# A change to a kernel

A Trainium2 kernel in raw Bass. Each change is traced through the code before it is run; then its result is given, and at the end why.

## The inputs

From the reference program:

~~~python
D_MODEL = 1024
BATCH = 1
SEQ = 1024
DEPTH = 1
ML_WIDTH = D_MODEL // 2
ML_HEADS = 4
ML_HEAD_DIM = ML_WIDTH // ML_HEADS
ML_CHUNK = 128
G_WIDTH = D_MODEL // 4
G_HEADS = 4
G_HEAD_DIM = G_WIDTH // G_HEADS
G_CHUNK = 128
C_WIDTH = D_MODEL // 4
C_GROUPS = 4
CONV_WIDTH = 31
MIX_WIDTH = ML_WIDTH + G_WIDTH + C_WIDTH
P_IN = 4 * ML_WIDTH + 2 * ML_HEADS + 2 * G_WIDTH + 2 * C_WIDTH
N_EXPERTS = 16
N_GROUPS = 4
EXPERTS_PER_GROUP = N_EXPERTS // N_GROUPS
TOP_K = 2
D_EXPERT = D_MODEL // 2
DEEPNORM_ALPHA = (2.0 * DEPTH) ** 0.25
DEEPNORM_BETA = (8.0 * DEPTH) ** -0.25
LN_EPS = 1e-5
kernel_name = "hybrid_mlstm_gmlp_conv_groupmoe_deepnorm"
~~~

The reference program's inputs, by name, type and shape:

~~~text
x: float32 [1, 1024, 1024]
w_in: float32 [1, 1024, 3080]
b_in: float32 [1, 3080]
mlstm_norm_w: float32 [1, 512]
gmlp_norm_w: float32 [1, 256]
gmlp_norm_b: float32 [1, 256]
gmlp_ws: float32 [1, 4, 128, 128]
gmlp_bs: float32 [1, 4, 128]
conv_w: float32 [1, 31, 256]
conv_b: float32 [1, 256]
conv_norm_w: float32 [1, 256]
conv_norm_b: float32 [1, 256]
w_out: float32 [1, 1024, 1024]
ln1_w: float32 [1, 1024]
ln1_b: float32 [1, 1024]
router_w: float32 [1024, 16]
router_b: float32 [16]
w_gate: float32 [1, 16, 1024, 512]
w_up: float32 [1, 16, 1024, 512]
w_down: float32 [1, 16, 512, 1024]
ln2_w: float32 [1, 1024]
ln2_b: float32 [1, 1024]
~~~

## The kernel

This version passes the check below. Parts that the changes do not touch are left out, as marked.

~~~python
from contextlib import ExitStack
import concourse.bass as bass
import numpy as np
from concourse import mybir
F32 = mybir.dt.float32
F32R = mybir.dt.float32r
I32 = mybir.dt.int32
BF16 = mybir.dt.bfloat16
ALU = mybir.AluOpType
AF = mybir.ActivationFunctionType
AX = mybir.AxisListType
P = 128
D = 1024
SEQ = 1024
KC = D // P
T = SEQ // P
# ... lines 17 to 23 left out
NE = 16
# ... lines 25 to 28 left out
ALPHA = 2.0 ** 0.25
LN_EPS = 1e-5
ML_EPS = 1e-6
# ... lines 32 to 49 stand in the diff
    def plus(self, d):
        n = self.n + d
        return Chunk(self.c + d, n, self.r + (n // 2 - self.n // 2))
def chunk_steps(eng, step, own=None):
# ... lines 54 to 68 left out
class Links:
    def __init__(self, eng, sem, name):
        self.eng, self.sem, self.n = eng, sem, 0
# ... lines 72 to 74 left out
    def done(self, ins):
        self.n += 1
        ins.then_inc(self.sem, 1)
        return self.base + self.n
    def link(self, ins):
        self.eng.wait_ge(self.sem, self.done(ins))
# ... lines 81 to 85 left out
def hybrid_kernel(nc, x, w_in, b_in, mlstm_norm_w, gmlp_norm_w, gmlp_norm_b, gmlp_ws, gmlp_bs,
# ... lines 87 to 89 left out
    with ctx:
        def sb(name, shape, dt=F32):
            return ctx.enter_context(nc.sbuf_tensor(name, shape, dt))
        def sem(name):
            return ctx.enter_context(nc.semaphore(name))
        def dram(name, shape, dt=F32):
            return nc.dram_tensor(name, shape, dt, kind="Internal").ap()
        x_tiles = x[0].rearrange("(t p) n -> t p n", p=P)
        out_tiles = out[0].rearrange("(t p) n -> t p n", p=P)
        win_v = w_in[0].rearrange("(p k) n -> p k n", k=KC)
        wout_v = w_out[0].rearrange("(k p) n -> k p n", p=P)
        gate_v = w_gate[0].rearrange("e (p k) n -> e p k n", k=KC)
        up_v = w_up[0].rearrange("e (p k) n -> e p k n", k=KC)
        down_v = w_down[0].rearrange("e (a p f) n -> e p a f n", a=2, p=P)
        k_dram = dram("k_scratch", (SEQ, MLW))
        v_dram = dram("v_scratch", (SEQ, MLW))
        og_dram = dram("og_scratch", (SEQ, MLW))
# ... lines 107 to 114 stand in the diff
        xT = WR[:, 0:16384].rearrange("p (h k n) -> p h k n", h=2, k=KC)
        wc = WR[:, 16384:24576].rearrange("p (h k n) -> p h k n", h=2, k=KC)
        wo = xT
        wg = wc
        wu = WR[:, 0:8192].rearrange("p (h k n) -> p h k n", h=2, k=KC)
        wd = WR[:, 8192:16384].rearrange("p (h k n) -> p h k n", h=2, k=FC)
        arena = sb("arena", [P, 12352 + 2048])
        stage = arena[:, 0:12288].rearrange("p (s n) -> p s n", s=UNITS)
        cpad = arena[:, 8192:8192 + 2 * 1056].rearrange("p (f n) -> p f n", f=2)
# ... lines 124 to 128 left out
        used = {"a": 0, "b": 0, "c": 0, "d": 0}
        def at(phase, *shape):
            n = int(np.prod(shape))
            o = used[phase]
            used[phase] = o + n
            assert used[phase] <= NF, (phase, used[phase])
            v = work[:, o:o + n]
            if len(shape) == 2:
                v = v.rearrange("p (a b) -> p a b", a=shape[0])
            elif len(shape) == 3:
                v = v.rearrange("p (a b c) -> p a b c", a=shape[0], b=shape[1])
            return v
        ident = sb("ident", [P, P])
        tri = sb("tri", [P, P])
        ones = sb("ones", [P, P])
        small = sb("small", [P, SMALL])
        small_used = [0]
        def sm(*shape):
            n = int(np.prod(shape))
            o = small_used[0]
            small_used[0] = o + n
            assert o + n <= SMALL, o + n
            v = small[:, o:o + n]
            if len(shape) == 2:
                v = v.rearrange("p (a b) -> p a b", a=shape[0])
            elif len(shape) == 3:
                v = v.rearrange("p (a b c) -> p a b c", a=shape[0], b=shape[1])
            return v
# ... lines 157 to 166 left out
        gatew = sm(2, T)
        st_a = sm(T, 6)
        mv_a = sm(T, 2)
        rs_a = sm(T)
        st_b = sm(HEADS, 6)
        mv_b = sm(HEADS, 2)
        rs_b = sm(HEADS)
        den = sm(HEADS)
        st_c = sm(2, 6)
        mv_c = sm(2)
# ... lines 177 to 192 stand in the diff
        mlw = at("a", MLW)
        gnw = at("a", 2, GW)
        wsT = at("a", HEADS, P)
# ... lines 196 to 227 left out
        x1s, x1T = rows[:, 1], rows[:, 2]
# ... lines 229 to 231 left out
        mx = at("c", T)
        whole = arena[:, 12352:14400].bitcast(BF16)
        hot_lo = whole[:, 0:2 * T * P].rearrange("p (i n) -> p i n", n=P)
        hot_hi = whole[:, 2 * T * P:2 * T * (P + 64)].rearrange("p (i n) -> p i n", n=64)
# ... lines 236 to 243 left out
        partf = at("c", 2, 2, T)
        hot_tile = at("c", 2 * T, 32)
# ... lines 246 to 257 stand in the diff
        def by_rows(v):
            return v.partition_broadcast(P)
        bias_loads = [(b_tm[:, i, 0:w], by_rows(b_in[0, c:c + w])) for i, (c, w) in
                       enumerate(((C_GATE, 2 * HEADS + GW), (C_GV, GW), (C_K, MLW), (C_V, MLW), (C_O, MLW)))]
# ... lines 262 to 271 left out
        st_full = [sem(f"stage{i}_loaded") for i in range(UNITS)]
        small_in, bias_in = sem("small_loaded"), sem("first_bias_loaded")
        made = sem("constants_made")
        xt_ready, xt_hi, xt_lo = sem("x_transposed"), sem("x_hi"), sem("x_lo")
        w_hi, w_lo, w_free = sem("weights_hi"), sem("weights_lo"), sem("weights_used")
        proj_done, proj_read = sem("projected"), sem("projection_read")
        act_done = sem("projection_activated")
        og_ready = sem("output_gate_ready")
        ev_out = [sem(f"spill{i}_stored") for i in range(4)]
        dve_own, act_own = sem("dve_own"), sem("act_own")
        ws_ready, ws_read = sem("ws_transposed"), sem("ws_copied")
        gv_stats, gv_rstd, z_ready, z_mixed, hb_ready, hb_out = (
            sem(n) for n in ("gv_stats", "gv_rstd", "z_ready", "z_mixed", "hb_ready", "hb_stored"))
        g_ln, g_logf, g_sums, g_u, g_uT, g_cm, g_back, g_m, g_bc, g_w, g_we, g_wk, g_nmT, g_nm, nm_out = (
            sem(n) for n in ("gate_log", "logf_ready", "gate_sums", "gate_u", "gate_u_transposed",
                             "cummax_ready", "cummax_back", "m_ready", "m_broadcast", "gate_args", "gate_weights",
                             "state_weights", "negM_transposed", "negM_rows", "negM_stored"))
        cv_sum, cv_mid, cv_sq, cv_var, cv_rstd, cv_norm, cv_done = (
            sem(n) for n in ("conv_sums", "conv_centred", "conv_squares", "conv_variance", "conv_rstd",
# ... lines 291 to 297 stand in the diff
            sem(n) for n in ("k_transposed", "kT_copied", "negM_masked", "decays_ready", "scores_ready",
                             "weighted_scores_ready", "numerators_ready", "inter_scaled", "numerators_summed",
                             "weighted_v_ready", "state_products_ready", "state_updated"))
        h_stats, h_std, ha_ready, hT_ps, xr_hi, xr_lo, y_half = (
            sem(n) for n in ("head_stats", "head_deviation", "ha_ready", "h_transposed", "h_hi", "h_lo", "out_projected"))
# ... lines 303 to 321 stand in the diff
            eng.wait_ge(signal, count)
            eng.sem_inc(waits_passed, 1)
# ... lines 324 to 348 left out
        def each_tile(eng, regs, body, own=None):
            g_reg, low, high = (eng.alloc_register(f"{regs}_{n}") for n in ("tile", "counts", "later_counts"))
            eng.reg_mov(g_reg, 0)
            for i, reg in enumerate((low, high)):
                eng.reg_mov(reg, eng.value_load(ntiles[0:1, i:i + 1], min_val=0, max_val=WORD))
            if own:
                own.settle()
            def one(e, last, more):
                if own:
                    own.settle()
                body(e, eng.snap(g_reg, min_val=0, max_val=TILES_MAX - 1), last, more)
                if own:
                    own.settle()
                eng.reg_add(g_reg, g_reg, 1)
            def expert(e, more):
                extra = eng.snap(eng.snap(low) & (T - 1), min_val=0, max_val=T - 1)
                eng.reg_mov(low, (eng.snap(low) >> 3) + ((eng.snap(high) & (T - 1)) << 21))
                eng.reg_mov(high, eng.snap(high) >> 3)
                with eng.If(extra > 0):
                    with eng.Fori(0, extra):
                        one(e, False, more)
                one(e, True, more)
            with eng.Fori(0, NE - 1) as i:
                expert(eng.snap(i, min_val=0, max_val=NE - 2), True)
            expert(NE - 1, False)
            if own:
                own.settle()
            return eng.snap(g_reg, min_val=NE, max_val=TILES_MAX)
        def load_unit(sp, e, u):
            sp.dma_start(unit_slot(u), unit_source(e, u)).then_inc(st_full[u], 16)
        def sp_experts(sp):
            sp.wait_ge(hT_ps, T)
# ... lines 381 to 387 stand in the diff
                e = sp.snap(i, min_val=1, max_val=NE - 1)
# ... lines 389 to 420 stand in the diff
                    pool.wait_ge(xe_in, 16 * j)
                pool.tensor_copy(tok1, tok[:, bass.ds(j, 1)]).then_inc(idx_ready, 1)
                if not first:
                    pool.wait_ge(xeT_ps, j)
                if first:
                    pool.wait_ge(idx_ready, 1)
                else:
# ... lines 428 to 457 stand in the diff
            flat = disp.rearrange("p t e -> p (t e)")
            pe.matmul(bank(0)[:, 0:n], stri, flat, start=True, stop=False)
# ... lines 460 to 478 left out
            def body(e, g, last_tile, more):
                pe.wait_ge(xe_lo, g + 1)
                for k in range(KC):
                    if k % 2 == 0:
                        pe.wait_ge(xw_lo, e * UNITS + k // 2 + 1)
                    for i, (hx, hw) in enumerate(PASSES):
                        last = pe.matmul(bank(0), XR[:, hx, k, :], wg[:, hw, k, :], start=(k == 0 and i == 0), stop=(k == KC - 1 and i == 2))
                    if last_tile and k % 2 == 1 and k < KC - 1:
                        last.then_inc(xw_used, 1)
                last.then_inc(gate_ps, 1)
                for a in range(2):
                    for k in range(KC):
                        if a == 0 and k % 2 == 0:
                            pe.wait_ge(xw_lo, e * UNITS + 4 + k // 2 + 1)
                        if a == 1 and k == KC // 2:
                            transpose_hidden(g, 0)
                        for i, (hx, hw) in enumerate(PASSES):
                            last = pe.matmul(bank(up_bank[a])[:, 0:DH2], XR[:, hx, k, :], wu[:, hw, k, a * DH2:(a + 1) * DH2],
                                             start=(k == 0 and i == 0), stop=(k == KC - 1 and i == 2))
                        if a == 1 and last_tile and k % 2 == 1 and k < KC - 1:
                            last.then_inc(xw_used, 1)
                    last.then_inc(up_ps, 1)
                transpose_rows(g + 1)
                transpose_hidden(g, 1)
                pe.wait_ge(y_sb, PRIMED + g)
                for f in range(FC):
                    if f % 2 == 0:
                        pe.wait_ge(hr_lo, 2 * g + f // 2 + 1)
                    pe.wait_ge(xw_lo, e * UNITS + 8 + f + 1)
                    for i, (hx, hw) in enumerate(PASSES):
                        for half in range(2):
                            last = pe.matmul(bank(2 + half), HR[:, hx, f, :], wd[:, hw, f, half * 512:half * 512 + 512],
                                             start=(f == 0 and i == 0), stop=(f == FC - 1 and i == 2))
# ... lines 512 to 517 stand in the diff
            act.wait_ge(lg_read, PRIMED + T)
            act.activation(rt[:, 0], logits, AF.Exp, scale=-1.0).then_inc(rt_exp, 1)
            def split_hi(e, u, before):
# ... lines 521 to 523 left out
                act.activation(unit_split(u, 0), unit_slot(u), AF.Copy).then_inc(xw_hi, 1)
# ... lines 525 to 527 left out
            def rows_hi(j):
                act.wait_ge(xeT_ps, j + 1)
                act.activation(XR[:, 0], psum[:, 4:6, :].rearrange("p a (k n) -> p (a k) n", n=P), AF.Copy).then_inc(xe_hi, 1)
# ... lines 531 to 533 left out
            def hidden_hi(g, a):
                act.wait_ge(hidT_ps, 2 * g + a + 1)
                act.activation(HR[:, 0, 2 * a:2 * a + 2], bank(hidT_bank[a])[:, 0:DH2].rearrange("p (f n) -> p f n", f=2), AF.Copy).then_inc(hr_hi, 1)
            def body(e, g, last_tile, more):
                def split(*units):
                    if last_tile and more:
                        for u in units:
                            split_hi(e + 1, u, (e, g))
                act.wait_ge(gate_ps, g + 1)
                act.activation(sil, bank(0), AF.Silu).then_inc(sil_sb, 1)
                split(0, 1)
                hidden_hi(g, 0)
                split(2)
                hidden_hi(g, 1)
                split(3)
                act.wait_ge(up_ps, 2 * g + 2)
# ... lines 550 to 573 stand in the diff
            def grp(v):
                return v.rearrange("p t (g e) -> p (t g) e", g=NG)
            def over(v, n):
                return v.unsqueeze(2).to_broadcast([P, T, n])
            dve.tensor_copy(ones_bf, ones[:, :])
            dve.tensor_tensor(stri, tri[:, :], ident[:, :], ALU.subtract)
# ... lines 580 to 607 left out
            dve.tensor_tensor(disp, rtv(3), rtv(4), ALU.add).then_inc(dispatch_ready, 1)
# ... lines 609 to 620 left out
            own.link(dve.tensor_copy(sloti[:, :, :], slot))
            own.link(dve.tensor_scalar(parts[:, 0], sloti[:, :, :], P - 1, None, ALU.bitwise_and))
            own.link(dve.tensor_scalar(parts[:, 1], sloti[:, :, :], 7, None, ALU.logical_shift_right))
            own.link(dve.tensor_copy(partf, parts[:, :, :, :]))
            dve.tensor_tensor(hot_lo, i_lo.unsqueeze(1).to_broadcast([P, 2 * T, P]),
                              partf[:, 0].rearrange("p a t -> p (a t)").unsqueeze(2).to_broadcast([P, 2 * T, P]), ALU.is_equal)
            own.link(dve.tensor_tensor(hot_tile, i_lo[:, 0:32].unsqueeze(1).to_broadcast([P, 2 * T, 32]),
# ... lines 628 to 634 stand in the diff
            own.link(dve.tensor_reduce(packed_sum, packing, AX.X, ALU.add))
            dve.tensor_copy(ntiles[0:1, 0:2], packed_sum)
            dve.tensor_scalar(ntiles[0:1, 2:3], cnt[0:1, 3, NE - 1:NE], 1.0 / P, None, ALU.mult)
# ... lines 638 to 647 stand in the diff
            def rows_lo(j):
# ... lines 649 to 655 stand in the diff
                split_lo(0, u)
            def hidden(g, a):
                half = slice(a * DH2, (a + 1) * DH2)
                dve.wait_ge(up_ps, 2 * g + a + 1)
                dve.wait_ge(sil_sb, g + 1)
                dve.tensor_tensor(hid[:, half], sil[:, half], bank(up_bank[a])[:, 0:DH2], ALU.mult).then_inc(hid_sb, 1)
            def hidden_lo(g, a):
                dve.wait_ge(hr_hi, 2 * g + a + 1)
                dve.tensor_tensor(HR[:, 1, 2 * a:2 * a + 2], bank(hidT_bank[a])[:, 0:DH2].rearrange("p (f n) -> p f n", f=2),
                                  HR[:, 0, 2 * a:2 * a + 2].bitcast(F32), ALU.subtract).then_inc(hr_lo, 1)
            def body(e, g, last_tile, more):
                def split(*units):
                    if last_tile and more:
                        for u in units:
                            split_lo(e + 1, u)
                hidden(g, 0)
                split(0)
                hidden_lo(g, 0)
                hidden(g, 1)
                split(1)
                hidden_lo(g, 1)
                split(2, 3)
# ... lines 678 to 708 stand in the diff
                sp.dma_start(stage[:, t, :], x_tiles[t]).then_inc(st_full[t], 16)
            load_x_tile(0)
            n = 0
# ... lines 712 to 721 left out
                    for t in range(1, T):
                        load_x_tile(t)
            for k in range(KC):
# ... lines 725 to 730 stand in the diff
                sp.dma_start(kin[b], k_dram[rng, :].rearrange("p (h n) -> p h n", h=HEADS)).then_inc(kq_in[b], 16)
                sp.dma_start(qin[b], q_dram[:, :, rng]).then_inc(kq_in[b], 16)
                sp.dma_start(vau[b][:, :, 0:DH], v_dram[rng, :].rearrange("p (h n) -> p h n", h=HEADS)).then_inc(v_in[b], 16)
            def load_nm(ch):
                sp.dma_start(nm[ch.b], nm_dram[bass.ds(ch.c * HEADS, HEADS), :].partition_broadcast(P)).then_inc(nm_in[ch.b], 16)
            def load_og_hb(ch):
                b, rng = ch.b, bass.ds(ch.c * P, P)
                sp.dma_start(hbin[b], hb_dram[rng, :]).then_inc(og_hb_in[b], 16)
                sp.dma_start(og[b], og_dram[rng, :].rearrange("p (h n) -> p h n", h=HEADS)).then_inc(og_hb_in[b], 16)
            def load_x(ch):
# ... lines 741 to 747 stand in the diff
                    sp.wait_ge(ii_ps, ch.c + 1)
                    load_nm(ahead)
# ... lines 750 to 758 left out
            first = Chunk(0, 0, 0)
# ... lines 760 to 773 left out
            for i, v in enumerate((ln1_w, ln1_b)):
                sp.dma_start(ln1[:, i, :], v[0].partition_broadcast(P)).then_inc(ln1_in, 16)
            sp.dma_start(rw, router_w.rearrange("(p k) e -> p k e", k=KC)).then_inc(ln1_in, 16)
            chunk_steps(sp, step)
            sp_experts(sp)
# ... lines 779 to 785 stand in the diff
            pool.affine_select(out=ident[:, :], in_=ident[:, :], compare_op=ALU.not_equal, fill=1.0, base=0,
                               pattern=[[-1, P]], channel_multiplier=1).then_inc(made, 1)
            pool.affine_select(out=tri[:, :], in_=ones[:, :], compare_op=ALU.is_ge, fill=0.0, base=0,
                               pattern=[[1, P]], channel_multiplier=-1).then_inc(made, 1)
            for i in range(NE // 2):
                pool.memset(place[:, i:i + 1], float(T ** i))
            pool.iota(i_lo, pattern=[[1, P]], base=0, channel_multiplier=0, allow_small_or_imprecise_dtypes=True)
# ... lines 793 to 796 left out
            for dst, src in small_loads:
                pool.dma_start(dst, src).then_inc(small_in, 16)
            pool.wait_ge(small_in, 16 * SMALL_LOADS)
            pool.affine_select(out=wsl, in_=wsl, compare_op=ALU.is_ge, fill=0.0, base=0,
                               pattern=[[0, HEADS], [-1, P]], channel_multiplier=1).then_inc(made, 1)
            def mask(ch):
                v = nm[ch.b]
                pool.wait_ge(nm_in[ch.b], 16 * ch.r + 16)
                pool.tensor_tensor(v, v, nmask.unsqueeze(1).to_broadcast([P, HEADS, P]), ALU.add).then_inc(nm_masked, 1)
            def weigh_v(ch):
# ... lines 807 to 810 left out
                pool.tensor_tensor(vw, vau[b], w4[:, 0, bass.ds(ch.c * HEADS, HEADS)].unsqueeze(2).to_broadcast([P, HEADS, DH + 1]),
                                   ALU.mult).then_inc(vw_sb, 1)
# ... lines 813 to 853 left out
        def _(pe):
            pe.wait_ge(made, 2)
# ... lines 856 to 888 left out
            pe.wait_ge(made, 3)
# ... lines 890 to 896 left out
            pe.matmul(bank(5)[:, NC_:2 * NC_], ones[:, :], gt[:, 2, :], start=True, stop=True).then_inc(g_sums, 1)
# ... lines 898 to 913 left out
            pe.matmul(bank(5)[:, 64:64 + 2 * NC_], ones[0:1, :], grow[0:1, 1:3, :], start=True, stop=True).then_inc(g_bc, 1)
# ... lines 915 to 944 left out
            def numerators(ch):
# ... lines 946 to 952 left out
                if ch.n >= 2:
                    pe.wait_ge(lg_read, PRIMED + c - 2)
# ... lines 955 to 981 left out
            def transpose_x1(ch):
                pe.wait_ge(ln1_in, 48)
# ... lines 984 to 986 left out
                else:
                    pe.wait_ge(num_sb, T)
                    pe.wait_ge(lg_read, PRIMED + ch.c)
                for k in range(KC):
                    last = pe.transpose(psum[:, 2 + k // 4, (k % 4) * P:(k % 4 + 1) * P], x1s[:, k:D:KC], ident[:, :])
                last.then_inc(x1T_ps, 1)
            def route(ch):
# ... lines 994 to 996 left out
                last.then_inc(lg_ps, 1)
# ... lines 998 to 1037 left out
        def _(act):
            own = Links(act, act_own, "act_links")
            def x_hi(t):
                act.wait_ge(xt_ready, t + 1)
                b = 4 + 2 * (t % 2)
                act.activation(xT[:, 0, :, t * P:(t + 1) * P], psum[:, b:b + 2, :].rearrange("p a (k n) -> p (a k) n", n=P),
                               AF.Copy).then_inc(xt_hi, 1)
# ... lines 1045 to 1116 left out
            def scale_inter(ch):
# ... lines 1118 to 1120 left out
                for h in range(HEADS):
                    o = (h % 2) * (DH + 1)
                    last = act.activation(num[:, h, :], psum[:, 4 + h // 2, o:o + DH + 1], AF.Copy,
                                          scale=w4[:, 2, bass.ds(ch.c * HEADS + h, 1)])
                last.then_inc(inter_sb, 1)
            def deviation(dst, var, eps, stats, count, signal):
                act.wait_ge(stats, count)
                act.activation(dst, var, AF.Sqrt, bias=eps).then_inc(signal, 1)
            def copy_x1T(ch):
                act.wait_ge(x1T_ps, PRIMED + ch.c + 1)
                act.wait_ge(lg_ps, PRIMED + ch.c)
                act.activation(x1T, psum[:, 2:4, :].rearrange("p a n -> p (a n)"), AF.Copy).then_inc(x1T_sb, 1)
            def split_h(ch):
# ... lines 1134 to 1139 left out
                act.activation(hi[:, 6:8, :], acc[:, :, bass.ds(ch.c * P, P)], AF.Copy).then_inc(xr_hi, 1)
# ... lines 1141 to 1174 left out
        def _(dve):
            own = Links(dve, dve_own, "dve_links")
            own.link(dve.memset(gT[:, 2, :], 0.0))
            def x_lo(t):
                dve.wait_ge(xt_hi, t + 1)
                b = 4 + 2 * (t % 2)
                dve.tensor_tensor(xT[:, 1, :, t * P:(t + 1) * P], psum[:, b:b + 2, :].rearrange("p a (k n) -> p (a k) n", n=P),
                                  xT[:, 0, :, t * P:(t + 1) * P].bitcast(F32), ALU.subtract).then_inc(xt_lo, 1)
            def split_lo(g, u):
                n, width = 4 * g + u, GROUPS[g][1]
                dve.wait_ge(w_hi, n + 1)
                dve.tensor_tensor(wc[:, 1, 2 * u:2 * u + 2, 0:width],
                                  staged_unit(n)[:, 0:2 * width].rearrange("p (k n) -> p k n", k=2),
                                  wc[:, 0, 2 * u:2 * u + 2, 0:width].bitcast(F32), ALU.subtract).then_inc(w_lo, 1)
# ... lines 1189 to 1198 left out
            for g in range(2):
                for t in range(T):
# ... lines 1201 to 1211 left out
                    dve.tensor_tensor(ev[:, t % 2, 0:GW], bank(t % 4)[:, o:o + GW], b_tm[:, g, o:o + GW], ALU.add).then_inc(proj_read, 1)
                    if g == 0 and t + 2 < T:
                        x_lo(t + 2)
                    if g == 1 and t == 3:
                        dve.wait_ge(g_ln, 1)
                        dve.scalar_tensor_tensor(tab(2), f_pre, 0.0, tab(1), ALU.min, ALU.subtract).then_inc(g_logf, 1)
# ... lines 1218 to 1228 left out
            def gate_sums():
# ... lines 1230 to 1233 left out
                dve.tensor_tensor(gt[:, 6, :], gt[:, 4, :], uS, ALU.add).then_inc(g_u, 1)
            for j in range(JOBS):
# ... lines 1236 to 1241 left out
                if f >= 2:
                    dve.tensor_scalar(acc[:, f - 2, half * 512:half * 512 + 512], bank(j % 4), bq_fm[:, 4 + f:5 + f], None,
                                      ALU.add).then_inc(proj_read, 1)
                else:
                    dve.wait_ge(act_done, 2 * T + 4)
                    dve.scalar_tensor_tensor(cpad[:, f, TAPS - 1 + half * 512:TAPS - 1 + half * 512 + 512], bank(j % 4),
                                             bq_fm[:, 4 + f:5 + f], acc[:, f, half * 512:half * 512 + 512],
                                             ALU.add, ALU.mult).then_inc(proj_read, 1)
# ... lines 1250 to 1263 left out
            def z_norm():
# ... lines 1265 to 1269 left out
                dve.tensor_tensor(gvs, gvs, gnw[:, 1:2, :].to_broadcast([P, T, GW]), ALU.add).then_inc(z_ready, 1)
# ... lines 1271 to 1284 left out
            def mix_z(h):
                dve.wait_ge(z_mixed, h + 1)
                v = ug[:, :, h * GHD:(h + 1) * GHD]
                dve.scalar_tensor_tensor(v, bank((4, 6, 7, 4)[h]).rearrange("p (t n) -> p t n", t=T), bs_col[:, h:h + 1], v,
                                         ALU.add, ALU.mult).then_inc(hb_ready, 1)
            def gate_args():
# ... lines 1291 to 1298 left out
                dve.tensor_scalar(gt[:, 0, :], gt[:, 7, :], -1.0, None, ALU.mult).then_inc(g_w, 1)
            def weigh_og(j):
                s = j % 4
                dve.wait_ge(act_done, 2 * T + 4 + j + 1)
                dve.tensor_tensor(ev[:, s, :], ev[:, s, :], mlw, ALU.mult).then_inc(og_ready, 1)
            cvr = gvs.rearrange("p t n -> p (t n)").rearrange("p (f n) -> p f n", f=2)
            s, taps = 0, 1
            for g in range(3, 7):
                for j in range(JOBS):
# ... lines 1308 to 1314 left out
                    if g == 3:
                        dve.tensor_scalar(ev[:, s % 4, :], bank(j % 4), bq_fm[:, j // 2:j // 2 + 1], None, ALU.add).then_inc(proj_read, 1)
                    else:
                        dve.tensor_tensor(ev[:, s % 4, :], bank(j % 4), b_tm[:, g - 2, :], ALU.add).then_inc(proj_read, 1)
                    s += 1
                    for _ in range(2 if j % 2 else 1):
                        if taps < TAPS:
                            dve.wait_ge(dve_own, tapped)
                            tapped = tap(taps)
                            taps += 1
                            if taps == TAPS:
                                dve.wait_ge(dve_own, tapped)
                                dve.sem_inc(taps_done, 1)
# ... lines 1328 to 1339 left out
                    if g == 6 and j == 3:
                        dve.wait_ge(g_we, 1)
                        dve.tensor_scalar(w4[:, 0, :], w4[:, 0, :], KSCALE, None, ALU.mult).then_inc(g_wk, 1)
# ... lines 1343 to 1357 left out
            def split_wout(ks):
                for k in ks:
                    dve.wait_ge(w_hi, 28 + k + 1)
                    dve.tensor_tensor(wo[:, 1, k, :], staged_unit(28 + k), wo[:, 0, k, :].bitcast(F32), ALU.subtract).then_inc(w_lo, 1)
            def weigh_scores(ch):
# ... lines 1363 to 1365 left out
                dve.scalar_tensor_tensor(v, bank(1).rearrange("p (h n) -> p h n", h=HEADS), KSCALE, v, ALU.mult, ALU.mult).then_inc(pt_sb, 1)
            def residual1(ch, half):
# ... lines 1368 to 1370 left out
                dve.scalar_tensor_tensor(v, v, ALPHA, bank(6 + half), ALU.mult, ALU.add).then_inc(y_summed, 1)
            def statistics1(ch):
# ... lines 1373 to 1375 left out
                wait_apart(dve, dve_own, own.done(last))
                dve.bn_aggr(mv_c, st_c).then_inc(r_stats, 1)
            def norm1(ch):
                v = xin[ch.b]
                dve.wait_ge(r_std, ch.c + 1)
                own.link(dve.reciprocal(rs_c, rs_c))
                own.link(dve.tensor_scalar(v, v, mv_c[:, 0:1], rs_c, ALU.subtract, ALU.mult))
            def scale1(ch):
# ... lines 1384 to 1390 stand in the diff
                dve.wait_ge(inter_sb, ch.c + 1)
                for i in range(2):
                    v = num[:, 2 * i:2 * i + 2, :]
                    last = dve.tensor_tensor(v, psum[:, 2 + i, 0:2 * (DH + 1)].rearrange("p (h n) -> p h n", h=2), v, ALU.add)
# ... lines 1395 to 1402 left out
            def divide(ch):
# ... lines 1404 to 1413 left out
                wait_apart(dve, dve_own, own.done(last))
# ... lines 1415 to 1417 left out
            def finish_h(ch):
# ... lines 1419 to 1424 left out
                dve.tensor_tensor(ha, ha, og[ch.b], ALU.mult).then_inc(ha_ready, 1)
            def read_logits(ch):
                dve.wait_ge(lg_ps, PRIMED + ch.c + 1)
                dve.tensor_copy(logits[:, bass.ds(ch.c, 1), :], bank(2)[:, 0:NE].unsqueeze(1)).then_inc(lg_read, 1)
            def split_h(ch):
                xr = XRb[ch.b]
# ... lines 1431 to 1487 left out
~~~

## The check

Each version is built for the chip and then run in the instruction-level simulator with its race detector on. The run must end, and the outputs must be finite and agree with the reference within bounds. A version can fail by a data race, a semaphore race, a deadlock, NaN or inf, wrong values, a read of memory that it has not written, or a refusal by the build. The simulator fills memory that was never written with NaN and refuses most reads of bytes that still belong to an earlier tile.

## Change 1, to the kernel above

~~~diff
--- before.py
+++ after.py
@@ -32,18 +32,18 @@
 KSCALE = DH ** -0.5
 NEG = -1.0e30
 TILES_MAX = (2 * SEQ + NE * (P - 1)) // P
-SMALL = 1136
+SMALL = 1160
 UNITS = 12
 C_Q, C_K, C_V, C_O, C_GATE = 0, MLW, 2 * MLW, 3 * MLW, 4 * MLW
 C_GU = C_GATE + 2 * HEADS
 C_GV = C_GU + GW
 C_CA = C_GV + GW
 GROUPS = [(C_GATE, 2 * HEADS + GW), (C_GV, GW), (C_CA, 2 * CW), (C_Q, MLW), (C_K, MLW), (C_V, MLW), (C_O, MLW)]
-SETS = 5
 JOBS = 8
 DH2 = DE // 2
 PASSES = ((0, 0), (1, 0), (0, 1))
 PRIMED = 1
+ADDED = 32
 class Chunk:
     def __init__(self, c, n, r):
         self.c, self.n, self.r, self.b = c, n, r, n % 2
@@ -107,8 +107,8 @@
         hb_dram = dram("hb_scratch", (SEQ, GW))
         q_dram = dram("q_scratch", (P, HEADS, SEQ))
         nm_dram = dram("nm_scratch", (T * HEADS, P))
-        x1_dram = dram("x1_scratch", (SEQ, D))
-        y_dram = dram("y_scratch", ((TILES_MAX + 1) * P, D))
+        x1_dram = dram("x1_scratch", (P + SEQ, D))
+        acc_dram = dram("sum_scratch", (P + SEQ, D))
         WR = sb("split_weights", [P, 24576], F32R)
         XR = sb("split_rows", [P, 2, KC, P], F32R)
         HR = sb("split_hidden", [P, 2, FC, P], F32R)
@@ -177,16 +177,18 @@
         rs_c = sm(1)
         mv_f = sm(T, 2)
         rs_f = sm(T)
-        shift_f = sm(T)
+        gate_slot = sm(32)
         rb = sm(NE)
         i_lo = sm(P)
         i_desc = sm(NE)
         i_thr = sm(T - 1)
         i_tok = sm(1)
         tok1 = sb("tile_tokens", [P, 1], I32)[:, :]
+        tok_out = sb("tile_sums", [P, 1], I32)[:, :]
         parts = sb("slot_parts", [P, 2, 2, T], I32)
         sloti = sb("slot_index", [P, 2, T], I32)
         tok = sb("token_index", [P, 32], I32)
+        tok_sums = sb("sum_index", [P, 32], I32)
         ntiles = sb("extra_tiles", [1, 3], I32)
         place = sm(NE // 2)
         b_tm = at("a", 5, 512)
@@ -246,12 +248,17 @@
         tok_sum = at("c", 64)
         packing = at("c", 2, NE // 2)[0:1]
         packed_sum = at("c", 2)[0:1]
+        gate_rest = at("c", 2 * T)
+        gate_sum = at("c", 96)
+        unused = at("c", 32)
+        gate_parts = at("c", 24).bitcast(BF16).rearrange("p (i n) -> p i n", i=3)
+        hot_gate = at("c", 48 * T * 2).bitcast(BF16).rearrange("p (i n) -> p i n", n=96)
+        used["d"] = 3072
         sil = at("d", DE)
         hid = at("d", DE)
         xe = at("d", D)
         ys = at("d", D)
         ln2 = at("d", 2, D)
-        last_rows = at("d", D)
         psum = ctx.enter_context(nc.psum_tensor("banks", [P, 8, 512], F32))
         def bank(i):
             return psum[:, i, :]
@@ -291,7 +298,7 @@
                              "conv_normed", "conv_branch_done"))
         kq_in, v_in, nm_in, og_hb_in, x_in = (
             [sem(f"{n}_loaded{b}") for b in range(2)] for n in ("kq", "v", "negM", "gate_hb", "x"))
-        fin_std, fin_norm = sem("ln2_deviation"), sem("ln2_normed")
+        fin_std = sem("ln2_deviation")
         y_summed, taps_done = sem("out_projection_summed"), sem("taps_done")
         ones_col = sem("value_ones_column")
         kT_ps, kT_sb, nm_masked, e_sb, st_ps, pt_sb, ii_ps, inter_sb, num_sb, vw_sb, state_ps, c_sb = (
@@ -303,19 +310,21 @@
         r_stats, r_std, x1_ready, x1_out, x1T_ps, x1T_sb, lg_ps, lg_read = (
             sem(n) for n in ("ln1_stats", "ln1_deviation", "x1_ready", "x1_stored", "x1_transposed", "x1T_copied",
                              "logits_ready", "logits_read"))
-        ln1_in, ln2_in = sem("ln1_rows_loaded"), sem("ln2_rows_loaded")
+        ln1_in = sem("ln1_rows_loaded")
         rt_exp, dispatch_ready, rank_ps, hot_ready, tok_ps, tok_ready = (
             sem(n) for n in ("router_exp", "dispatch_ready", "ranks_ready", "one_hots_ready", "tokens_summed", "tokens_ready"))
         xw_hi, xw_lo, xw_used = sem("expert_hi"), sem("expert_lo"), sem("expert_units_used")
         idx_ready, xe_in, xeT_ps, xe_hi, xe_lo = (
             sem(n) for n in ("tile_tokens_ready", "rows_gathered", "rows_transposed", "rows_hi", "rows_lo"))
-        y_fill = sem("unused_rows_filled")
+        rows_filled = sem("unused_rows_filled")
+        gate_hot_ready, gate_sums_ps, gates_ready, sum_index_ready, out_idx_ready, acc_done = (
+            sem(n) for n in ("gate_one_hots_ready", "slot_gates_summed", "slot_gates_ready", "sum_index_ready",
+                             "tile_sums_ready", "sums_complete"))
         gate_ps, up_ps, sil_sb, hid_sb, hidT_ps, hr_hi, hr_lo, y_ps, y_sb, y_out = (
             sem(n) for n in ("gate_ready", "up_ready", "silu_ready", "hidden_ready", "hidden_transposed", "hidden_hi",
                              "hidden_lo", "down_ready", "down_copied", "down_stored"))
-        x1_back, y_in, stored = ([sem(f"{n}{i}") for i in range(SETS)] for n in ("x1_reloaded", "expert_rows_gathered", "stored"))
-        x1_scaled, fin_stats, fin_rstd, scaled_ready, out_ready = (
-            sem(n) for n in ("x1_scaled", "ln2_stats", "ln2_rstd", "ln2_scaled", "result_ready"))
+        acc_in = [sem(f"sums_loaded{i}") for i in range(T)]
+        fin_stats, out_ready, stored = (sem(n) for n in ("ln2_stats", "result_ready", "stored"))
         block = ctx.enter_context(nc.Block())
         waits_passed = sem("waits_passed")
         def wait_apart(eng, signal, count):
@@ -381,7 +390,7 @@
             for u in range(8):
                 load_unit(sp, 0, u)
             sp.wait_ge(lg_ps, PRIMED + T)
-            sp.wait_ge(x1_out, PRIMED + 16 * T)
+            sp.wait_ge(x1_out, PRIMED + 32 * T)
             for u in range(8, UNITS):
                 load_unit(sp, 0, u)
             with sp.Fori(1, NE) as i:
@@ -389,32 +398,16 @@
                 for u in range(UNITS):
                     sp.wait_ge(xw_lo, UNITS * (e - 1) + u + 1)
                     load_unit(sp, e, u)
-            sp.wait_ge(tok_ready, 1)
-            tiles = sp.value_load(ntiles[0:1, 2:3], min_val=NE, max_val=TILES_MAX)
-            filled = sp.alloc_register("filled")
-            sp.reg_mov(filled, 0)
-            with sp.Fori(tiles, TILES_MAX + 1) as i:
-                j = sp.snap(i, min_val=NE, max_val=TILES_MAX)
-                sp.dma_start(y_dram[bass.ds(j * P, P), :].rearrange("p (k n) -> p k n", k=KC),
-                             ones[:, :].unsqueeze(1).to_broadcast([P, KC, P])).then_inc(y_fill, 16)
-                sp.reg_add(filled, filled, 16)
-            def reload_x1(t):
-                sp.dma_start(final(t, 2), x1_dram[t * P:(t + 1) * P, :]).then_inc(x1_back[t % SETS], 16)
             sp.wait_ge(xw_lo, UNITS * NE)
-            for t in range(SETS):
-                reload_x1(t)
+            sp.wait_ge(acc_done, 1)
             for t in range(T):
-                if t == T - 1:
-                    sp.wait_ge(y_fill, sp.snap(filled))
+                sp.dma_start(final(t), acc_dram[P + t * P:P + (t + 1) * P, :]).then_inc(acc_in[t], 16)
+            for t in range(T):
                 sp.wait_ge(out_ready, t + 1)
-                sp.dma_start(out_tiles[t], final(t, 0)).then_inc(stored[t % SETS], 16)
-                if t + SETS < T:
-                    reload_x1(t + SETS)
-            for i in range(SETS):
-                sp.wait_ge(stored[i], 16 * len(range(i, T, SETS)))
-        def final(t, i):
-            n = 3 * (t % SETS) + i
-            return arena[:, n * D:(n + 1) * D] if n < 14 else last_rows
+                sp.dma_start(out_tiles[t], final(t)).then_inc(stored, 16)
+            sp.wait_ge(stored, 16 * T)
+        def final(t):
+            return arena[:, t * D:(t + 1) * D]
         def pool_experts(pool, own):
             def gather(j, first=False):
                 if not first:
@@ -428,30 +421,28 @@
                     wait_apart(pool, idx_ready, j + 1)
                 pool.indirect_dma_start(out=xe, out_offset=None, in_=x1_dram,
                                         in_offset=bass.IndirectOffsetOnAxis(ap=tok1, axis=0)).then_inc(xe_in, 16)
-            pool.wait_ge(x1_out, PRIMED + 16 * T)
+            def add_rows(g):
+                pool.wait_ge(y_out, ADDED + 16 * g)
+                pool.tensor_copy(tok_out, tok_sums[:, bass.ds(g, 1)]).then_inc(out_idx_ready, 1)
+                pool.wait_ge(y_sb, PRIMED + g + 1)
+                wait_apart(pool, out_idx_ready, g + 1)
+                pool.indirect_dma_start(out=acc_dram, out_offset=bass.IndirectOffsetOnAxis(ap=tok_out, axis=0), in_=ys,
+                                        in_offset=None, compute_op=ALU.add).then_inc(y_out, 16)
+            def body(e, g, last, more):
+                gather(g + 1)
+                add_rows(g)
+            pool.wait_ge(x1_out, PRIMED + 32 * T)
+            pool.wait_ge(rows_filled, 32)
             pool.wait_ge(tok_ready, 1)
             gather(0, True)
-            total = each_tile(pool, "pool", lambda e, g, last, more: gather(g + 1))
+            for i, src in enumerate((ln2_w[0], ln2_b[0])):
+                pool.dma_start(ln2[:, i, :], src.partition_broadcast(P)).then_inc(y_out, 16)
+            pool.wait_ge(sum_index_ready, 1)
+            total = each_tile(pool, "pool", body)
             pool.wait_ge(xe_in, total * 16 + 16)
             wait_apart(pool, xeT_ps, total + 1)
-            for i, src in enumerate((ln2_w[0], ln2_b[0])):
-                pool.dma_start(ln2[:, i, :], src.partition_broadcast(P)).then_inc(ln2_in, 16)
-            pool.wait_ge(xw_lo, UNITS * NE)
-            wait_apart(pool, y_out, PRIMED + total * 16)
-            def fetch(t):
-                if t >= SETS:
-                    pool.wait_ge(stored[t % SETS], 16)
-                for i in range(2):
-                    pool.indirect_dma_start(out=final(t, i), out_offset=None, in_=y_dram,
-                                            in_offset=bass.IndirectOffsetOnAxis(ap=sloti[:, i, t:t + 1], axis=0)).then_inc(y_in[t % SETS], 16)
-            for t in range(3):
-                fetch(t)
-            pool.wait_ge(ln2_in, 32)
-            for t in range(T):
-                if t + 3 < T:
-                    fetch(t + 3)
-                pool.wait_ge(scaled_ready, t + 1)
-                pool.tensor_tensor(final(t, 0), final(t, 0), ln2[:, 1, :], ALU.add).then_inc(out_ready, 1)
+            wait_apart(pool, y_out, ADDED + total * 16)
+            pool.sem_inc(acc_done, 1)
         def pe_experts(pe):
             pe.wait_ge(dispatch_ready, 1)
             n = T * NE
@@ -512,6 +503,10 @@
                     if last_tile and f < FC - 1:
                         last.then_inc(xw_used, 1)
                 last.then_inc(y_ps, 1)
+            pe.wait_ge(gate_hot_ready, 1)
+            for i in range(2 * T):
+                last = pe.matmul(bank(3)[:, 0:96], hot_lo[:, i, :], hot_gate[:, i, :], start=(i == 0), stop=(i == 2 * T - 1))
+            last.then_inc(gate_sums_ps, 1)
             transpose_rows(0)
             each_tile(pe, "pe", body)
         def act_experts(act, own):
@@ -550,24 +545,15 @@
                 rows_hi(g + 1)
                 split(4, 5, 6, 7)
                 act.wait_ge(y_ps, g + 1)
-                act.wait_ge(y_out, PRIMED + g * 16)
-                act.activation(ys, psum[:, 2:4, :].rearrange("p a n -> p (a n)"), AF.Copy).then_inc(y_sb, 1)
-                act.wait_ge(y_sb, PRIMED + g + 1)
-                act.dma_start(y_dram[bass.ds(g * P, P), :], ys).then_inc(y_out, 16)
+                act.wait_ge(y_out, ADDED + g * 16)
+                act.activation(ys, psum[:, 2:4, :].rearrange("p a n -> p (a n)"), AF.Copy,
+                               scale=gate_slot[:, bass.ds(g, 1)]).then_inc(y_sb, 1)
                 split(8, 9, 10, 11)
+            act.wait_ge(gates_ready, 1)
             each_tile(act, "act", body, own)
-            def scale_x1(t):
-                act.wait_ge(x1_back[t % SETS], 16 * (t // SETS + 1))
-                act.activation(final(t, 2), final(t, 2), AF.Copy, scale=ALPHA).then_inc(x1_scaled, 1)
-            scale_x1(0)
-            scale_x1(1)
             for t in range(T):
                 act.wait_ge(fin_stats, t + 1)
-                act.activation(rs_f[:, t:t + 1], mv_f[:, t, 1:2], AF.Sqrt, bias=LN_EPS).then_inc(fin_std, 1)
-                if t + 2 < T:
-                    scale_x1(t + 2)
-                act.wait_ge(fin_rstd, t + 1)
-                act.activation(final(t, 1), final(t, 2), AF.Identity, scale=rs_f[:, t:t + 1], bias=shift_f[:, t:t + 1]).then_inc(fin_norm, 1)
+                act.activation(rs_f[:, t:t + 1], mv_f[:, t, 1:2], AF.Sqrt, bias=LN_EPS / ALPHA ** 2).then_inc(fin_std, 1)
         def dve_experts(dve, own):
             def rtv(i):
                 return rt[:, i]
@@ -628,7 +614,7 @@
                                        partf[:, 1].rearrange("p a t -> p (a t)").unsqueeze(2).to_broadcast([P, 2 * T, 32]), ALU.is_equal))
             dve.tensor_scalar(hot_hi[:, :, 0:32], hot_tile, i_tok, None, ALU.mult)
             for i in range(2):
-                last = dve.tensor_tensor(hot_hi[:, i * T:(i + 1) * T, 32:64], hot_tile[:, i * T:(i + 1) * T, :], over(i_lo[:, 0:T], 32), ALU.mult)
+                last = dve.tensor_tensor(hot_hi[:, i * T:(i + 1) * T, 32:64], hot_tile[:, i * T:(i + 1) * T, :], over(i_lo[:, 1:T + 1], 32), ALU.mult)
             last.then_inc(hot_ready, 1)
             own.link(dve.tensor_tensor(packing, cnt[0:1, 1, :].rearrange("p (a e) -> p a e", a=2),
                                        place[0:1].unsqueeze(1).to_broadcast([1, 2, NE // 2]), ALU.mult))
@@ -638,10 +624,22 @@
             dve.wait_ge(tok_ps, 1)
             own.link(dve.tensor_copy(tok_sum, bank(2)[:, 0:64]))
             dve.scalar_tensor_tensor(tok[:, :], tok_sum[:, 32:64], float(P), tok_sum[:, 0:32], ALU.mult, ALU.add).then_inc(tok_ready, 1)
+            dve.wait_ge(tok_ready, 1)
+            own.link(dve.tensor_scalar(unused, tok[:, :], 0.0, i_tok, ALU.is_equal, ALU.mult))
+            dve.tensor_tensor(tok_sums[:, :], tok[:, :], unused, ALU.add).then_inc(sum_index_ready, 1)
             of_both(gatew, 0)
             own.link(dve.tensor_tensor(mx, gatew[:, 0, :], gatew[:, 1, :], ALU.add))
             own.link(dve.reciprocal(mx, mx))
-            own.link(dve.tensor_tensor(gatew, gatew, mx.unsqueeze(1).to_broadcast([P, 2, T]), ALU.mult))
+            own.link(dve.scalar_tensor_tensor(gatew, gatew, 1.0 / ALPHA, mx.unsqueeze(1).to_broadcast([P, 2, T]), ALU.mult, ALU.mult))
+            gflat2 = gatew.rearrange("p a t -> p (a t)")
+            own.link(dve.tensor_copy(gate_parts[:, 0], gflat2))
+            own.link(dve.tensor_tensor(gate_rest, gflat2, gate_parts[:, 0], ALU.subtract))
+            own.link(dve.tensor_copy(gate_parts[:, 1], gate_rest))
+            own.link(dve.tensor_tensor(gate_parts[:, 2], gate_rest, gate_parts[:, 1], ALU.subtract))
+            for i in range(3):
+                last = dve.tensor_tensor(hot_gate[:, :, i * 32:(i + 1) * 32], hot_tile,
+                                         gate_parts[:, i].unsqueeze(2).to_broadcast([P, 2 * T, 32]), ALU.mult)
+            last.then_inc(gate_hot_ready, 1)
             def split_lo(e, u):
                 dve.wait_ge(xw_hi, e * UNITS + u + 1)
                 dve.tensor_tensor(unit_split(u, 1), unit_slot(u), unit_split(u, 0).bitcast(F32), ALU.subtract).then_inc(xw_lo, 1)
@@ -649,7 +647,13 @@
                 dve.wait_ge(xe_hi, j + 1)
                 dve.tensor_tensor(XR[:, 1], psum[:, 4:6, :].rearrange("p a (k n) -> p (a k) n", n=P), XR[:, 0].bitcast(F32),
                                   ALU.subtract).then_inc(xe_lo, 1)
-            for u in range(6):
+            for u in range(2):
+                split_lo(0, u)
+            dve.wait_ge(gate_sums_ps, 1)
+            own.link(dve.tensor_copy(gate_sum, bank(3)[:, 0:96]))
+            own.link(dve.tensor_tensor(gate_sum[:, 32:64], gate_sum[:, 32:64], gate_sum[:, 64:96], ALU.add))
+            dve.tensor_tensor(gate_slot, gate_sum[:, 0:32], gate_sum[:, 32:64], ALU.add).then_inc(gates_ready, 1)
+            for u in range(2, 6):
                 split_lo(0, u)
             rows_lo(0)
             for u in range(6, UNITS):
@@ -678,31 +682,23 @@
                 rows_lo(g + 1)
                 split(4, 5, 6, 7, 8, 9, 10, 11)
             each_tile(dve, "dve", body, own)
-            def gated(t, i):
-                xr = final(t, 2)
-                return dve.scalar_tensor_tensor(xr, final(t, i), gatew[:, i, t:t + 1], xr, ALU.mult, ALU.add)
-            for t in range(T + 1):
-                if t < T:
-                    dve.wait_ge(x1_scaled, t + 1)
-                    dve.wait_ge(y_in[t % SETS], 32 * (t // SETS + 1))
-                    first = own.done(gated(t, 0))
+            def finish(t):
+                r = rs_f[:, t:t + 1]
+                dve.wait_ge(fin_std, t + 1)
+                own.link(dve.reciprocal(r, r))
+                dve.scalar_tensor_tensor(final(t), final(t), r, ln2[:, 1, :], ALU.mult, ALU.add).then_inc(out_ready, 1)
+            dve.wait_ge(y_out, ADDED)
+            for t in range(T):
+                dve.wait_ge(acc_in[t], 16)
+                for i in range(2):
+                    last = dve.bn_stats(st_c[:, i, :], final(t)[:, i * 512:(i + 1) * 512])
+                wait_apart(dve, dve_own, own.done(last))
+                dve.bn_aggr(mv_f[:, t, :], st_c).then_inc(fin_stats, 1)
+                dve.wait_ge(fin_stats, t + 1)
+                own.link(dve.scalar_tensor_tensor(final(t), final(t), mv_f[:, t, 0:1], ln2[:, 0, :], ALU.subtract, ALU.mult))
                 if t > 0:
-                    r = rs_f[:, t - 1:t]
-                    dve.wait_ge(fin_std, t)
-                    own.link(dve.reciprocal(r, r))
-                    dve.scalar_tensor_tensor(shift_f[:, t - 1:t], mv_f[:, t - 1, 0:1], -1.0, r, ALU.mult, ALU.mult).then_inc(fin_rstd, 1)
-                if t < T:
-                    dve.wait_ge(dve_own, first)
-                    own.link(gated(t, 1))
-                    for i in range(2):
-                        last = dve.bn_stats(st_c[:, i, :], final(t, 2)[:, i * 512:(i + 1) * 512])
-                    wait_apart(dve, dve_own, own.done(last))
-                    dve.bn_aggr(mv_f[:, t, :], st_c).then_inc(fin_stats, 1)
-                if t == 1:
-                    dve.wait_ge(ln2_in, 32)
-                if t > 0:
-                    dve.wait_ge(fin_norm, t)
-                    dve.tensor_tensor(final(t - 1, 0), final(t - 1, 1), ln2[:, 0, :], ALU.mult).then_inc(scaled_ready, 1)
+                    finish(t - 1)
+            finish(T - 1)
         @block.sync
         def _(sp):
             def load_x_tile(t):
@@ -725,6 +721,10 @@
                 sp.wait_ge(w_lo, n - 8 + 1)
                 sp.dma_start(staged_unit(n), wout_v[k]).then_inc(st_full[n % 8], 16)
                 n += 1
+            sp.wait_ge(made, 3)
+            for rows_out in (x1_dram, acc_dram):
+                sp.dma_start(rows_out[0:P, :].rearrange("p (k n) -> p k n", k=KC),
+                             ones[:, :].unsqueeze(1).to_broadcast([P, KC, P])).then_inc(rows_filled, 16)
             def load_kqv(ch):
                 c, b = ch.c, ch.b
                 rng = bass.ds(c * P, P)
@@ -741,7 +741,8 @@
                 sp.dma_start(xin[ch.b], x[0][bass.ds(ch.c * P, P), :]).then_inc(x_in[ch.b], 16)
             def store_x1(ch):
                 sp.wait_ge(x1_ready, ch.c + 1)
-                sp.dma_start(x1_dram[bass.ds(ch.c * P, P), :], x1s).then_inc(x1_out, 16)
+                for rows_out in (x1_dram, acc_dram):
+                    sp.dma_start(rows_out[bass.ds(P + ch.c * P, P), :], x1s).then_inc(x1_out, 16)
             def step(ch):
                 ahead = ch.plus(2)
                 if ahead.n < T:
@@ -779,7 +780,7 @@
         @block.gpsimd
         def _(pool):
             own = Links(pool, sem("pool_own"), "pool_links")
-            for s in (lg_read, x1_out, x1T_ps, lg_ps, y_sb, y_out):
+            for s in (lg_read, x1_out, x1T_ps, lg_ps, y_sb):
                 pool.sem_inc(s, PRIMED)
             pool.memset(ones[:, :], 1.0)
             own.link(pool.memset(ident[:, :], 0.0))
@@ -1384,7 +1385,7 @@
                 v = xin[ch.b]
                 dve.wait_ge(ln1_in, 48)
                 own.link(dve.tensor_tensor(v, v, ln1[:, 0, :], ALU.mult))
-                dve.wait_ge(x1_out, PRIMED + 16 * ch.c)
+                dve.wait_ge(x1_out, PRIMED + 32 * ch.c)
                 dve.wait_ge(x1T_ps, PRIMED + ch.c)
                 dve.tensor_tensor(x1s, v, ln1[:, 1, :], ALU.add).then_inc(x1_ready, 1)
             def sum_numerators(ch):
~~~

### Trace

Step 1. The hunks in order.
- Constants: SMALL 1136 to 1160, SETS gone, ADDED = 32.
- DRAM: x1_dram gains P leading rows; y_dram gives way to acc_dram of P + SEQ rows.
- `small`: shift_f (8) out, gate_slot (32) in. New SBUF tensors are tok_out (4 bytes) and tok_sums (128 bytes per partition).
- Phase c gains gate_rest, gate_sum, unused, gate_parts and hot_gate. Phase d starts at 3072 and loses last_rows.
- Semaphores: the reload, fetch and scale sets go; rows_filled, gate_hot_ready, gate_sums_ps, gates_ready, sum_index_ready, out_idx_ready, acc_done and acc_in[8] come; `stored` becomes one.
- SP: the fill moves early, the final phase loads acc_dram, x1 is stored twice. x1_out waits use 32 per chunk.
- Pool: `add_rows` scatter-adds ys, ln2 loads count on y_out, y_out is no longer primed.
- PE: 16 matmuls into bank 3. ACT: ys is scaled by gate_slot and its DMA is gone. DVE: the token offset, tok_sums, gate parts, gate_slot and a new final normalisation.

Step 2. Space. `small` moves by 32 - 8 = 24, which matches 1160 - 1136. Phase d becomes sil 3072-3584, hid 3584-4096, xe 4096-5120, ys 5120-6144, ln2 6144-8192. NF is in a left-out line, so `used[phase] <= NF` cannot be closed. Apart from the small index tensors, the printed tensors come to WR 98304, arena 57600, XR 8192, HR 4096, constants 1536 and small 4640 bytes, 174368 in all. That leaves room for a `work` of 8192 floats, though the total cannot be formed.

Step 3. New view shapes. gate_parts is 24 floats = 48 bf16 = 3 x 16. hot_gate is 48*8*2 = 768 floats = 1536 bf16 = 16 x 96. Index i runs as (a t) in hot_lo, hot_tile and `gflat2` alike. The matmul has stationary [128 tokens, 128 slots] and moving [128, 96] with bf16 on both sides. Its output is 96 columns of bank 3, 384 bytes. All legal.

Step 4. Token numbers. hot_hi's second half now multiplies by `i_lo[:, 1:T + 1]`, the values 1..8, exact in bf16. Then tok = 128*(t+1) + p, from 128 to 1151. Does that match the rows? `store_x1` writes at `P + ch.c * P`, so yes. An unused slot sums to 0 and gathers x1_dram row 0, which holds ones.

Step 5. Can one scatter name a row twice? `unused` is (tok == 0) * i_tok, so an unused slot on partition p targets row p, in 0..127, each different. Real slots of a tile belong to one expert, and a token's two choices are different experts. The indices are unique, which the Trainium skill's DMA page requires of an accumulating scatter. Dump rows receive gate 0 times a finite y.

Step 6. Two scatters in flight would lose additions, by the same page. Tile 0: `pool.wait_ge(y_out, ADDED + 16 * g)` wants 32, the two ln2 loads. Tile 1 wants 48, tile 0's full completion. Tile 30 wants 512. Each add is issued only after its predecessor has landed. Partial increments cannot mislead: before 32 only the two loads exist, and afterwards one DMA is in flight. tok_out is rewritten after the same wait, and `wait_apart(pool, out_idx_ready, g + 1)` covers the copy.

Step 7. ys. ACT writes it after y_out >= 32 + 16g, so the former reader is finished. The scatter waits y_sb >= 1 + g + 1, set by that write. With y_out unprimed, the start value 0 agrees with ADDED = 32. PE rewrites banks 2 and 3 only after `y_sb, PRIMED + g`.

Step 8. Could pool's order lock up? Body g issues gather(g+1) and then add_rows(g). gather(g+1) needs xeT_ps >= g+1, from the previous trip. ACT reaches y of tile g only past `rows_hi(g + 1)`, which needs gather(g+1), already issued. At the last tile gather(total) reads column at most 31 of 32. The trip completes.

Step 9. The start-up chain. DVE signals gate_hot_ready before any split_lo. PE then runs the gate matmuls and only afterwards transpose_rows(0). DVE does units 0 and 1, needing ACT's xw_hi, then waits gate_sums_ps, which PE gives with no help from the splits. ACT waits gates_ready after its initial work. If its left-out start contains rows_hi(0), that needs xeT_ps, which depends on gate_hot_ready and gather(0), not on gates_ready. No cycle.

Step 10. Bank 3 neighbours. The earlier bank 3 user is x1T, copied by ACT before the last route and so before the dispatch. The next PE write there is tile 0's down product, whose y_sb wait is met by the priming alone. What keeps it from DVE's `own.link(dve.tensor_copy(gate_sum, bank(3)[:, 0:96]))`? PE's body 0 waits xe_lo >= 1, and rows_lo(0) follows that linked copy in DVE's order. Ordered.

Step 11. Gate numbers. gatew becomes gate/ALPHA, split into three bf16 parts that recover about 24 bits. Each dependent DVE operation is linked. Summing 64:96 into 32:64 and then adding 0:32 gives gate_slot. Every g in 0..30 falls inside 32 columns. A pointer scale on Copy at a register column already has the form used in scale_inter.

Step 12. Overlap of c and d. gather(0) fills xe at 4096 floats while DVE still uses rt and the gate buffers of phase c, and ln2 lands at 6144. Safety needs c's late buffers below 4096. The printed new ones add 16+96+32+24+768 = 936; the full c sum is left out. `used["d"] = 3072` reads as a bound over c but is not asserted. Phase b readers in `work` are behind tok_ready through the logits.

Step 13. x1 stores. Both DMAs of chunk c read x1s; the next overwrite waits `PRIMED + 32 * ch.c`, both in full. Pool and SP wait 1 + 256. Pool also waits rows_filled >= 32. The early fill reads ones after `made` >= 3, which pool reaches through its own small loads without needing anything that SP issues after this wait. The fill rows and the stores are disjoint.

Step 14. The ending. acc_done follows y_out >= 32 + 16*total. The loads into arena 0..8191 also follow xw_lo = 192, after every stage read. acc_in is separate per tile. DVE waits y_out >= 32 for ln2, takes bn_stats, bn_aggr, waits fin_stats before st_c is reused, and links (v - mean)*w. Then finish(t-1) waits fin_std >= t, links the reciprocal, and forms v*r + b. Tile 0 is finished in trip 1, tile 7 after the loop. `stored` is awaited only at its total, 128.

Step 15. Mathematics. LN(ALPHA*x1 + y) with eps equals LN(x1 + y/ALPHA) with eps/ALPHA squared. acc starts as x1 and gains gate*y/ALPHA twice. The Sqrt bias is the new value `LN_EPS / ALPHA ** 2`. Earlier calls pass float biases too; whether constants are registered is not printed, and the ScalarE page allows immediates.

Step 16. Weighing. No printed line leads to a fault. The riskiest new access is the read-modify-write scatter into acc_dram, closed by `pool.wait_ge(y_out, ADDED + 16 * g)` with unique rows from `unused`. What remains open is unseen: NF, phase c's extent, and the new bias constant. The forecast is a pass.

Verdict before the run: it passes the check (chance of passing: 82 in 100).

### Result

The version passed the check. It also gave the right result on a Trainium2 chip.

## Why change 1 passed

A near version failed with a data race:

~~~text
RaceCondition: Single-core race (core 0)
READ(token_index) without proper synchronization with prior op WRITE(token_index) which is DVE instruction #599, but this READ is only synchronized with DVE instructions through #598.
Prior Instruction I-6231 : DVE TensorScalarPtr wait:S[dve_own]>=R[DVE_tmp_6228] out=[dt.int32@token_index_set:[[32, 128], [1, 32]]] in=[dt.float32@work_set+1928:[[9130, 128], [1, 32]], 128, dt.float32@work_set+1896:[[9130, 128], [1, 32]]] op0=AluOpType.mult reverse0=False op1=AluOpType.add reverse1=False apply_transpose=False is_tensor_scalar_addr=False is_scalar_tensor_tensor=True is_tensor_tensor_scan=False negate_second_output=False  update:S[tokens_ready]++1
[cut]
~~~

From that version to this one (the hunks that bear on the fault; 8 others are left out):

~~~diff
--- before.py
+++ after.py
@@ -624,4 +625,5 @@
             own.link(dve.tensor_copy(tok_sum, bank(2)[:, 0:64]))
             dve.scalar_tensor_tensor(tok[:, :], tok_sum[:, 32:64], float(P), tok_sum[:, 0:32], ALU.mult, ALU.add).then_inc(tok_ready, 1)
+            dve.wait_ge(tok_ready, 1)
             own.link(dve.tensor_scalar(unused, tok[:, :], 0.0, i_tok, ALU.is_equal, ALU.mult))
             dve.tensor_tensor(tok_sums[:, :], tok[:, :], unused, ALU.add).then_inc(sum_index_ready, 1)
~~~

The easiest place to break was a DVE result read again by DVE. `dve.scalar_tensor_tensor(tok[:, :], ...).then_inc(tok_ready, 1)` writes tok. The change adds two DVE reads of it, for `unused` and `tok_sums`. The `then_inc` signals but holds nothing back; `dve.wait_ge(tok_ready, 1)` makes DVE wait for that write before the first read.

The near version lacks that line. Its message names the tok write, I-6231, as DVE instruction #599, and says the read of token_index is synchronized only through #598. #598 is likely the linked `tok_sum` copy just before. The message as printed cuts off the reader. It is likely the `unused` operation, since the printed Pool gather waits for tok_ready. The message supplies the rule that the read must be synchronized with the write; the VectorE page says likewise that the DRAIN does not make a same-engine read-after-write safe.

The other new risks are closed too. Accumulating scatters follow one another through `pool.wait_ge(y_out, ADDED + 16 * g)`, and `unused` keeps the dump rows distinct. The x1 stores use counts of 32, and `dve.wait_ge(fin_stats, t + 1)` orders each mean before its use.

The trace in hindsight. The forecast was right. Steps 5 and 6 closed the scatter, but the trace never checked the tok write against the DVE reads that follow it: step 4 checked only tok's values and step 11 only the gate chain's links. So it missed the place where the near version raced. 

Steps 2, 9, 12 and 15 left points on unprinted lines. The near message gives a `work` row of 9130, above the 8192 that phase d needs. It puts `tok_sum` at 1896; if this version keeps that offset, 64 + 16 + 2 + 936 brings phase c to 2914, below 3072. The pass also settles that the build accepts the new Sqrt bias.

To carry over. When a change makes an engine read a buffer that it wrote just before only for other engines, check that a wait on the reader's own engine covers that write, directly (as here, on the semaphore which that write increments) or through another engine, or that an explicit drain stands between, because `then_inc` alone orders nothing on it.
